# A change to a kernel

A Trainium2 kernel in raw Bass. Each change is traced through the code before it is run; then its result is given, and at the end why.

## The inputs

From the reference program:

~~~python
D_MODEL = 1024
BATCH = 1
SEQ = 256
DEPTH = 1
RET_HEADS = 4
RET_QK_DIM = 128
RET_V_DIM = 256
RET_CHUNK = 128
ROPE_BASE = 10000.0
MOBA_HEADS = 8
MOBA_HEAD_DIM = 128
MOBA_BLOCK = 256
MOBA_TOPK = 3
MOBA_Q_CHUNK = 16
D_FF = 2816
CONV_WIDTH = 3
NORM_EPS = 1e-6
RET_QK = RET_HEADS * RET_QK_DIM
RET_V = RET_HEADS * RET_V_DIM
MOBA_W = MOBA_HEADS * MOBA_HEAD_DIM
IN_SPLITS = (RET_QK, RET_QK, RET_V, RET_V, MOBA_W, MOBA_W, MOBA_W)
D_IN = RET_QK * 2 + RET_V * 2 + MOBA_W * 3
kernel_name = "hybrid_retention_moba_convffn"
_drawn_inputs = setup_inputs
def setup_inputs(seed: int = 0) -> dict:
    key = jax.random.key(seed)
    ks = jax.random.split(key, 18)
    f32 = jnp.float32
    def nrm(k, shape, fan_in):
        return jax.random.normal(k, shape, f32) * (fan_in ** -0.5)
    def gain(k, shape):
        return 1.0 + 0.02 * jax.random.normal(k, shape, f32)
    def small(k, shape):
        return 0.02 * jax.random.normal(k, shape, f32)
    L = DEPTH
    return {
        "x": jax.random.normal(ks[0], (BATCH, SEQ, D_MODEL), f32),
        "attn_norm": gain(ks[1], (L, D_MODEL)),
        "w_in": nrm(ks[2], (L, D_MODEL, D_IN), D_MODEL),
        "ret_norm_gain": gain(ks[3], (L, RET_V)),
        "ret_norm_bias": small(ks[4], (L, RET_V)),
        "moba_q_gain": gain(ks[5], (L, MOBA_HEAD_DIM)),
        "moba_k_gain": gain(ks[6], (L, MOBA_HEAD_DIM)),
        "w_ret_o": nrm(ks[7], (L, RET_V, D_MODEL), RET_V),
        "w_moba_o": nrm(ks[8], (L, MOBA_W, D_MODEL), MOBA_W),
        "w_gate": nrm(ks[9], (L, D_MODEL, 2 * D_MODEL), D_MODEL),
        "b_gate": small(ks[10], (L, 2 * D_MODEL)),
        "w_out": nrm(ks[11], (L, D_MODEL, D_MODEL), D_MODEL),
        "ffn_norm": gain(ks[12], (L, D_MODEL)),
        "w_up": nrm(ks[13], (L, D_MODEL, 2 * D_FF), D_MODEL),
        "conv_w": nrm(ks[14], (L, CONV_WIDTH, 2 * D_FF), CONV_WIDTH),
        "conv_b": small(ks[15], (L, 2 * D_FF)),
        "w_down": nrm(ks[16], (L, D_FF, D_MODEL), D_FF),
    }
def setup_inputs(seed=0):
    import zlib
    import numpy as np
    out = dict(_drawn_inputs(seed))
    spreads = {}
    factors = {'attn_norm': 3.532,
     'ret_norm_gain': 8.0,
     'ret_norm_bias': 8.0,
     'moba_q_gain': 8.0,
     'moba_k_gain': 8.0,
     'b_gate': 8.0,
     'ffn_norm': 12.365,
     'conv_b': 12.013}
    for name, (base, spread) in spreads.items():
        noise = np.random.default_rng([zlib.crc32(name.encode()), seed]).standard_normal(out[name].shape)
        drawn = base * np.exp(spread * noise) if base else spread * noise
        out[name] = __import__('jax').numpy.asarray(drawn.astype(out[name].dtype))
    for name, factor in factors.items():
        out[name] = (out[name] * factor).astype(out[name].dtype)
    return out
~~~

## The kernel

This version passes the check below. Parts that the changes do not touch are left out, as marked.

~~~python
import math
import numpy as np
import concourse.bass as bass
from concourse import mybir
from contextlib import ExitStack
P = 128
SEQ, D = 256, 1024
NT = SEQ // P
KT = D // P
RET_HEADS, RET_QK, RET_V = 4, 128, 256
MOBA_HEADS, HEAD = 8, 128
D_FF = 2816
# ... lines 13 to 15 left out
SLOTS = 4
# ... lines 17 to 23 left out
QK_SCALE = 1.0 / math.sqrt(HEAD)
MASKED = -3.0e38
(V_R0, V_R1, Q_R, K_R, G_R0, G_R1, Q_M0, Q_M1, K_M0, K_M1, V_M0, V_M1,
 GATE_R0, GATE_R1, RET_O0, RET_O1, GATE_M0, GATE_M1, MOBA_O0, MOBA_O1,
 OUT0, OUT1, UP0) = range(23)
TOKEN_BLOCKS = (V_R0, V_R1, Q_M0, Q_M1, K_M0, K_M1, V_M0, V_M1, OUT0, OUT1, UP0)
DOWN_FIRST_HALF = 2 * (UP0 + UP_BLOCKS)
OUT_PIECES = ((0, 0, 512), (0, 512, 1024), (1, 0, 512), (1, 512, 768), (1, 768, 1024))
HALVES = DOWN_FIRST_HALF + DOWN_HALVES
# ... lines 33 to 39 stand in the diff
    return UNITS[name][0] + j
COL_Q_GAIN, COL_K_GAIN, COL_RET_GAIN, COL_RET_BIAS, COL_GATE_BIAS, COL_CONV = 0, 1, 2, 10, 18, 34
CONV_COLS = 16 * UP_BLOCKS
COLS = COL_CONV + CONV_COLS
def hybrid_layer(nc, x, x_chan0, x_chan1, x_chan2, x_chan3, weights, gain_row_in, cols, ident_in, mask_in, rotary_in, decay_in, out):
    f32 = mybir.dt.float32
    f32r = mybir.dt.float32r
    u16 = mybir.dt.uint16
    ALU = mybir.AluOpType
# ... lines 49 to 51 left out
    with ExitStack() as ctx:
        def sb(name, shape, dt=f32):
            return ctx.enter_context(nc.sbuf_tensor(name, shape, dt))
        def sem(name):
            return ctx.enter_context(nc.semaphore(name))
        raw = [sb(f"w_raw{r}", [P, HALF_ELEMS]) for r in range(SLOTS)]
        inv_x = sb("inv_x", [P, 2])
        h_hi = sb("h_hi", [P, KT, SEQ], f32r)
        h_lo = sb("h_lo", [P, KT, SEQ], f32r)
        a_hi = sb("a_hi", [P, D_FF // P, SEQ], f32r)
        a_lo = sb("a_lo", [P, D_FF // P, SEQ], f32r)
# ... lines 63 to 79 left out
        area = sb("area", [P, 8192])
        x_head = sb("xs", [P, 2 * KT + 2048])
        w_pair = [w_pair0, w_pair1, w_pair2, w_pair3]
        xs, gain_col = x_head[:, 2 * KT:], x_head[:, 0:KT]
        ys = sb("ys", [P, 2048])
# ... lines 85 to 87 left out
        cos_t = area[:, 0:256]
        sin_t = area[:, 256:512]
        rotary = area[:, 0:512]
        decay = area[:, 512:2048]
        ret_t = area[:, 0:2048].rearrange("p (k s) -> p k s", k=KT)
        gates = area[:, 0:2048].rearrange("p (k s) -> p k s", k=KT)
        qr_t = area[:, 2048:3072].rearrange("p (h s) -> p h s", h=RET_HEADS)
        kr_t = area[:, 3072:4096].rearrange("p (h s) -> p h s", h=RET_HEADS)
        v_r = [part[:, KT:2 * KT, :].rearrange("p (t h) d -> p t h d", t=NT) for part in (a_hi, a_lo)]
        ret_p = [part[:, 0:6, :].rearrange("p k s -> p (k s)").rearrange("p (h s) -> p h s", h=RET_HEADS)
                 for part in (a_hi, a_lo)]
        qm_t = area[:, 2048:4096].rearrange("p (h s) -> p h s", h=MOBA_HEADS)
        km_t = area[:, 4096:6144].rearrange("p (h s) -> p h s", h=MOBA_HEADS)
        g_t = area[:, 6144:8192].rearrange("p (k s) -> p k s", k=KT)
        v_m = area[:, 6144:8192].rearrange("p (t d) -> p t d", t=NT)
        probs_t = area[:, 2048:5120].rearrange("p (h s) -> p h s", h=MOBA_HEADS)
        gain_row = area[:, 5120:6144]
        PAD = 2
        u_in = area[:, 0:2 * 4 * (PAD + SEQ)].rearrange("p (b m s) -> p b m s", b=2, m=4)
        conv = area[:, 2064:2064 + 2048].rearrange("p (b m s) -> p b m s", b=2, m=4)
        xg_hi, xg_lo = a_hi[:, 0:KT, :], a_lo[:, 0:KT, :]
        square_out = a_hi[:, 2 * KT:2 * KT + 4, :].rearrange("p k s -> p (k s)")
        square_out2 = a_lo[:, 2 * KT:2 * KT + 4, :].rearrange("p k s -> p (k s)")
        discard = a_hi[:, 2 * KT:2 * KT + 4, :].rearrange("p k (i c) -> p (k i) c", c=P)
        prod = area[:, 6144:7168].rearrange("p (b m s) -> p b m s", b=2, m=2)
        x_tok = xs[:, :].rearrange("p (t d) -> p t d", t=NT)
        x_t = xs[:, :].rearrange("p (k s) -> p k s", k=KT)
        hn_t = area[:, 2048:4096].rearrange("p (k s) -> p k s", k=KT)
        y_tok = ys[:, :].rearrange("p (t d) -> p t d", t=NT)
        qn = xs[:, :].rearrange("p (b t d) -> p b t d", b=2, t=NT)
        ret_probs = xs[:, 0:1536].rearrange("p (h s) -> p h s", h=4)
# ... lines 119 to 124 stand in the diff
                  for part in (area[:, 5120:6144], ys[:, 1024:2048])]
        bank = [ctx.enter_context(nc.psum_tensor(f"bank{i}", [P, 512], f32)) for i in range(8)]
        raw_loaded = [sem(f"raw_loaded{r}") for r in range(SLOTS)]
        head_loaded = {(n, q): raw_loaded[n] if q == cuts[-2] else sem(f"head_loaded{n}{q}")
                       for n, cuts in enumerate(HEAD_CUTS) for q in cuts[:-1]}
        x_chan_loaded = [sem(f"x_chan_loaded{c}") for c in range(len(X_PIECES))]
        xg_hi_ready = sem("xg_hi_ready")
        xg_lo_ready = sem("xg_lo_ready")
# ... lines 133 to 140 left out
        unit_made = sem("unit_made")
        unit_read = [sem(f"unit_read{k}") for k in range(4)]
# ... lines 143 to 157 left out
        gn_stats_ready = sem("gn_stats_ready")
        gn_rstd_ready = sem("gn_rstd_ready")
        sums_qk = sem("sums_qk")
        inv_qk_ready = sem("inv_qk_ready")
        ret_affine = sem("ret_affine")
        ret_gated = sem("ret_gated")
        ret_hi_ready = sem("ret_hi_ready")
        ret_split = sem("ret_split")
# ... lines 166 to 171 stand in the diff
        merged_split = sem("merged_split")
        out_summed = sem("out_summed")
        sums_x2 = sem("sums_x2")
        inv_x2_ready = sem("inv_x2_ready")
        xn2_ready = sem("xn2_ready")
        up_summed = sem("up_summed")
        h2_hi_ready = sem("h2_hi_ready")
        pads_ready = sem("pads_ready")
# ... lines 180 to 196 left out
        def ubank(u):
            return bank[4 + u % 4]
        def wait_unit_read(eng, u):
            eng.wait_ge(unit_read[u % 4], u // 4 + 1)
# ... lines 201 to 206 left out
        def w_parts(n, r=None):
            r = n % SLOTS if r is None else r
# ... lines 209 to 216 left out
        def _(sp):
            def load_quarters(n, q0):
                q1 = q0 + HEAD_CUTS[n][1]
                part = weights[n, 32 * q0:32 * q1, :].rearrange("g (s c) -> (g s) c", c=512 * (q1 - q0))
                sp.dma_start(raw[n][:, 512 * q0:512 * q1], part).then_inc(head_loaded[n, q0], 16)
            def load_x_chan(c, piece):
                k0, k1 = X_PIECES[c]
                a, z = 2 * KT + SEQ * k0 if k0 else 0, 2 * KT + SEQ * k1
                sp.dma_start(x_head[:, a:z], piece).then_inc(x_chan_loaded[c], 16)
# ... lines 226 to 236 left out
            for q in (0, 2):
                for n in (2, 3):
                    load_quarters(n, q)
                if q == 0:
                    for t in range(NT):
                        sp.dma_start(y_tok[:, t, :], x_view[:, t, :]).then_inc(x_loaded[t], 16)
            sp.dma_start(ident[:, :], ident_in).then_inc(ident_loaded, 16)
            for r in range(SLOTS):
                sp.wait_ge(lo_ready, r + 1)
                sp.dma_start(raw[r][:, :], weights[SLOTS + r]).then_inc(raw_loaded[r], 16)
                if r == 0:
                    sp.dma_start(rotary, rotary_in).then_inc(rotary_loaded, 16)
                if r == SLOTS - 1:
                    sp.dma_start(decay, decay_in).then_inc(tables_loaded, 16)
                    sp.dma_start(mask[:, :], mask_in).then_inc(tables_loaded, 16)
                    sp.dma_start(col[:, :], cols).then_inc(tables_loaded, 16)
            def turn_queries(q, t):
# ... lines 254 to 268 stand in the diff
            for n in range(SLOTS * (ROUNDS + 1), HALVES):
                sp.wait_ge(lo_ready, n - SLOTS + 1)
                sp.dma_start(raw[n % SLOTS][:, :], weights[n]).then_inc(raw_loaded[n % SLOTS], 16)
            for q, (t, c0, c1) in enumerate(OUT_PIECES):
                sp.wait_ge(out_ready, q + 1)
                sp.dma_start(out_view[:, t, c0:c1], y_tok[:, t, c0:c1]).then_inc(stored, 16)
            sp.wait_ge(stored, 16 * len(OUT_PIECES))
        @block.gpsimd
        def _(pool):
# ... lines 278 to 285 left out
            def split_words(q):
                for t in range(NT):
                    wait_bank_read(pool, Q_M0 + q, t)
                    if q:
                        pool.wait_ge(unit_made, unit("ret_t1", 1) + 1)
                    nc.gpsimd.tensor_copy(planes[q][:, t], qn[:, q, t].bitcast(u16).rearrange("p (c w) -> p w c", w=2))\
                        .then_inc(planes_ready, 1)
            nc.gpsimd.memset(w_parts(SLOTS - 1)[1][:, 0:P].bitcast(f32), 0.0).then_inc(zeros_ready, 1)
# ... lines 294 to 297 left out
            pool.wait_ge(gn_stats_ready, 1)
            inv_sqrt(gn_rstd[:, :], gn_mv[:, :, 1], 1.0, 8).then_inc(gn_rstd_ready, 1)
            for q in range(4):
                pool.wait_ge(sums_qk, 2 * (q + 1))
                inv_sqrt(inv_qk[:, q, :], ss_qk[:, q, :], 1.0 / HEAD, 8).then_inc(inv_qk_ready, 1)
                if q == 0:
                    split_words(0)
                    pool.wait_ge(tables_loaded, 48)
                    nc.gpsimd.tensor_tensor(col[:, COL_K_GAIN:COL_K_GAIN + 1], col[:, COL_K_GAIN:COL_K_GAIN + 1],
# ... lines 307 to 313 stand in the diff
                pool.wait_ge(sums_x2, 2 * t + 1)
                step(nc.gpsimd.tensor_scalar(inv_x2[:, t:t + 1], ss_x2[:, 2 * t:2 * t + 1], 1.0 / D, EPS,
                                             ALU.mult, ALU.add))
                pool.wait_ge(sums_x2, 2 * t + 2)
                step(nc.gpsimd.tensor_scalar(inv_x2[:, t:t + 1], ss_x2[:, 2 * t + 1:2 * t + 2], 1.0 / D,
                                             inv_x2[:, t:t + 1], ALU.mult, ALU.add))
                nc.gpsimd.tensor_tensor(inv_x2[:, t:t + 1], inv_x2[:, t:t + 1], neg_half[:, 0:1], ALU.pow)\
                    .then_inc(inv_x2_ready, 1)
        @block.tensor
        def _(pe):
# ... lines 324 to 327 left out
            def start_unit(name, j):
                u = unit(name, j)
                if u >= 4:
                    wait_unit_read(pe, u - 4)
                return ubank(u)
            def token_half(out_banks, n, tiles, first, last):
                hi, lo = (w.rearrange("p (k c) -> p k c", k=4) for w in w_parts(n))
                for kk, t in [(kk, t) for kk in range(4) for t in range(NT)]:
                    k = tiles[kk]
                    s_hi, s_lo = (part[:, k, P * t:P * t + P] for part in (h_hi, h_lo))
# ... lines 338 to 342 left out
            def value_products(k):
                for b in (V_R0, V_R1):
# ... lines 345 to 359 left out
                    for t in range(NT):
                        ins = mm(value_bank(b, t), xg_hi[:, k, P * t:P * t + P], lo, start=False, stop=(k == KT - 1))
# ... lines 362 to 371 left out
            def channel_half(banks, n, slot, r_hi, r_lo, h):
                hi, lo = (w.rearrange("p (k c) -> p k c", k=4) for w in w_parts(n, slot))
                for m in range(4):
                    o = banks[m // 2][:, SEQ * (m % 2):SEQ * (m % 2) + SEQ]
                    for kk in range(4):
# ... lines 377 to 380 left out
                        ins = mm(o, s_lo, r_hi[:, k, :], start=False, stop=(k == KT - 1 and m % 2 == 1))
                return ins
            def channel_block(b, r_hi, r_lo, between=None):
                for h in range(2):
                    n = 2 * b + h
                    pe.wait_ge(lo_ready, n + 1)
                    if b == G_R0:
                        pe.wait_ge(h_ready, h + 1)
                    if h == 0:
                        wait_bank_free(b)
                    channel_half([block_bank(b, 0), block_bank(b, 1)], n, n % SLOTS, r_hi, r_lo, h)\
                        .then_inc(half_used, 1)
                    if h == 0 and between:
                        between()
            def transposes(name, j, pieces):
                o = start_unit(name, j)
                for c, piece in enumerate(pieces):
                    ins = nc.tensor.transpose(o[:, P * c:P * c + P], piece, ident[:, :])
                ins.then_inc(unit_made, 1)
# ... lines 400 to 404 left out
            zeros = w_parts(SLOTS - 1)[1][:, 0:P]
# ... lines 406 to 411 left out
            def inv_rows():
# ... lines 413 to 418 left out
                ins.then_inc(unit_made, 1)
            def tail_ret_scores():
                for h in range(RET_HEADS):
# ... lines 422 to 426 left out
                    mm(o[:, SEQ:SEQ + P], kr_t[:, h, P:SEQ], qr_t[:, h, P:SEQ], start=False, stop=True)\
                        .then_inc(unit_made, 1)
# ... lines 429 to 433 left out
            def tail_ret_out():
                wait_bank_read(pe, V_R0, 1)
                wait_bank_read(pe, V_R1, 1)
                for h in range(RET_HEADS):
                    pe.wait_ge(ret_p_split, h + 1)
                    o = start_unit("ret_out", h)
                    v0, v1 = ([part[:, t, h, :] for part in v_r] for t in range(NT))
                    p0, p1, p2 = ([part[:, h, P * c:P * c + P] for part in ret_p] for c in range(3))
                    split_product(o[:, 0:RET_V], p0, v0, True, False)
                    split_product(o[:, RET_V:2 * RET_V], p1, v0, False, False)
                    split_product(o[:, RET_V:2 * RET_V], p2, v1, False, True).then_inc(unit_made, 1)
            def tail_ret_transpose(g):
                for j in range(2):
                    i = 2 * g + j
                    wait_unit_read(pe, unit("ret_out", i))
                    transposes(f"ret_t{g}", j,
                               [y_tok[:, t, P * k:P * k + P] for k in (2 * i, 2 * i + 1) for t in range(NT)])
            def tail_scores(g):
                for j in range(4):
                    h = 4 * g + j
                    if j == 0:
                        pe.wait_ge(queries_joined, 2 * g + 2)
                        wait_unit_read(pe, unit(f"k_m{g}", 1))
                    o = start_unit(f"scores{g}", j)
# ... lines 458 to 468 stand in the diff
                for j in range(2):
# ... lines 470 to 476 stand in the diff
                                 start=False, stop=(i == 1))
                    ins.then_inc(unit_made, 1)
            for k in range(KT):
                value_products(k)
                if k == 6:
                    inv_rows()
            channel_block(Q_R, xg_hi, xg_lo)
            channel_block(K_R, xg_hi, xg_lo)
            channel_block(G_R0, h_hi, h_lo)
            tail_ret_scores()
            channel_block(G_R1, h_hi, h_lo)
# ... lines 488 to 491 left out
            token_block(K_M0)
            tail_ret_transpose(1)
            token_block(K_M1)
            head_transposes("k_m0", K_M0, qn[:, 0])
            token_block(V_M0)
            head_transposes("k_m1", K_M1, qn[:, 1])
            token_block(V_M1)
            tail_scores(0)
# ... lines 500 to 511 stand in the diff
            channel_block(MOBA_O1, a_hi[:, KT:2 * KT], a_lo[:, KT:2 * KT])
            def one_tile(o, n, t, kh, first, last, after=None):
                hi, lo = (w.rearrange("p (k c) -> p k c", k=4) for w in w_parts(n))
                for kk in range(4):
                    k = 4 * kh + kk
                    s_hi, s_lo = (part[:, k, P * t:P * t + P] for part in (h_hi, h_lo))
                    mm(o, s_hi, hi[:, kk, :], start=(first and kk == 0), stop=False)
                    mm(o, s_hi, lo[:, kk, :], start=False, stop=False)
# ... lines 520 to 530 left out
            for t in range(NT):
                for q in range(4):
# ... lines 533 to 541 left out
                    elif t == 1:
# ... lines 543 to 545 left out
            for t in range(NT):
                wait_bank_read(pe, OUT0, t)
                o = block_bank(UP0, t)
                for h in range(2):
                    n = 2 * UP0 + h
                    pe.wait_ge(lo_ready, n + 1)
                    wait_unit_read(pe, unit(f"h2_t{t}", h))
# ... lines 553 to 556 left out
                    elif t == 1:
                        ins.then_inc(half_used, 1)
            def up_half(b, n, free, slot, jj, h):
# ... lines 560 to 562 left out
                channel_half([bank[2 * jj], bank[2 * jj + 1]], n, slot, h_hi, h_lo, h).then_inc(half_used, 1)
# ... lines 564 to 568 left out
            with pe.Fori(1, UP_BLOCKS // 2) as i:
# ... lines 570 to 574 left out
            for j in range(DOWN_HALVES):
# ... lines 576 to 580 left out
                if last:
                    for t, first, end in OUT_PIECES:
# ... lines 583 to 588 left out
                        for kk in range(2):
                            s_hi, s_lo = (a[:, 2 * j + kk, P * t:P * t + P] for a in (a_hi, a_lo))
# ... lines 591 to 595 left out
                for kk, t in [(kk, t) for kk in range(2) for t in range(NT)]:
                    k = 2 * j + kk
                    s_hi, s_lo = (a[:, k, P * t:P * t + P] for a in (a_hi, a_lo))
# ... lines 599 to 606 left out
        def _(act):
            A = nc.scalar.activation
            nc.scalar.preload_act_table(ACT.Square)
            def split(n, r=None, count=None):
                r = n % SLOTS if r is None else r
                act.wait_ge(raw_loaded[r], 16 * (n // SLOTS + 1) if count is None else count)
                if not isinstance(n, int) or n >= SLOTS:
                    act.wait_ge(half_used, n - (SLOTS - 1))
                A(w_parts(n, r)[0], raw[r][:, :], ACT.Copy).then_inc(hi_ready, 1)
            def split_quarter(n, q):
# ... lines 617 to 619 left out
                A(w_parts(n)[0][:, c], raw[n][:, c], ACT.Copy).then_inc(piece_hi, 1)
            def xg_high(k):
                A(xg_hi[:, k, :], x_t[:, k, :], ACT.Identity, scale=gain_col[:, k:k + 1]).then_inc(xg_hi_ready, 1)
            for c, (k0, k1) in enumerate(X_PIECES):
                act.wait_ge(x_chan_loaded[c], 16)
                for k in range(k0, k1):
# ... lines 626 to 628 left out
                    if k == 5:
                        for t, scratch in enumerate((square_out, square_out2)):
                            act.wait_ge(x_loaded[t], 16)
                            A(scratch, y_tok[:, t, :], ACT.Square, accum_out=ss_x[:, t:t + 1]).then_inc(sums_x[t], 1)
            def copy_block(b, dst):
                for t in range(NT):
                    act.wait_ge(half_used, 2 * b + 2)
                    A(dst(t), block_bank(b, t)[:, :], ACT.Copy).then_inc(bank_read[b % 2], 1)
            def ret_values_high(b):
                for t in range(NT):
# ... lines 639 to 641 left out
                    A(v_r[0][:, t, h:h + 2, :], value_bank(b, t).rearrange("p (h d) -> p h d", h=2), ACT.Identity,
                      scale=inv_x[:, t:t + 1]).then_inc(v_hi_ready, 1)
            def ret_probs_high():
                for h in range(RET_HEADS):
                    wait_unit_read(act, unit("ret_scores", h))
                    A(ret_p[0][:, h, :], ret_probs[:, h, :], ACT.Copy).then_inc(ret_p_hi_ready, 1)
            def h_high():
                for kh in range(2):
# ... lines 650 to 652 left out
                    else:
                        wait_unit_read(act, unit("inv_row", 0))
                    A(h_hi[:, k, :], hn_t[:, k, :], ACT.Copy).then_inc(h_hi_ready, 1)
            def keys_read(g):
                act.wait_ge(gains_ready, 1)
                act.wait_ge(queries_joined, 2)
                for t in range(NT):
                    u = unit(f"k_m{g}", t)
                    act.wait_ge(unit_made, u + 1)
                    A(km_t[:, 4 * g:4 * g + 4, P * t:P * t + P], ubank(u)[:, :].rearrange("p (h s) -> p h s", h=4),
                      ACT.Identity, scale=col[:, COL_K_GAIN:COL_K_GAIN + 1]).then_inc(unit_read[u % 4], 1)
            def silu_gates(b):
                act.wait_ge(half_used, 2 * b + 2)
                for j in range(2):
                    k = 4 * (b - G_R0) + 2 * j
                    A(g_t[:, k:k + 2, :], block_bank(b, j)[:, :].rearrange("p (m s) -> p m s", m=2), ACT.Silu)\
                        .then_inc(bank_read[b % 2], 1)
            def square_heads(b):
# ... lines 671 to 673 left out
                for t in range(NT):
                    for h in range(4):
                        ins = A(discard[:, 4 * t + h, :], block_bank(b, t)[:, HEAD * h:HEAD * h + HEAD], ACT.Square,
                                accum_out=ss_qk[:, b - Q_M0, 4 * t + h:4 * t + h + 1])
                    ins.then_inc(sums_qk, 1)
            def sigmoid_gates(b, first, bias):
                act.wait_ge(half_used, 2 * b + 2)
                for j in range(2):
                    if first == GATE_M0:
                        wait_bank_read(act, RET_O1, 1)
                    for i in range(2):
                        k = 4 * (b - first) + 2 * j + i
                        c = COL_GATE_BIAS + bias + k
                        ins = A(gates[:, k, :], block_bank(b, j)[:, SEQ * i:SEQ * i + SEQ], ACT.Sigmoid,
                                bias=col[:, c:c + 1])
                    ins.then_inc(bank_read[b % 2], 1)
            def ret_read(g):
                for j in range(2):
                    u = unit(f"ret_t{g}", j)
                    act.wait_ge(unit_made, u + 1)
                    for i in range(2):
                        k = 4 * g + 2 * j + i
                        ins = A(ret_t[:, k, :], ubank(u)[:, SEQ * i:SEQ * i + SEQ], ACT.Identity,
                                scale=col[:, COL_RET_GAIN + k:COL_RET_GAIN + k + 1],
                                bias=col[:, COL_RET_BIAS + k:COL_RET_BIAS + k + 1])
                    ins.then_inc(unit_read[u % 4], 1)
                for j in range(2 * g, 2 * g + 2):
                    act.wait_ge(ret_gated, j + 1)
                    A(a_hi[:, 2 * j:2 * j + 2, :], ret_t[:, 2 * j:2 * j + 2, :], ACT.Copy).then_inc(ret_hi_ready, 1)
            def exps(g):
                act.wait_ge(neg_max_ready, g + 1)
                for j in range(4):
                    for c, (lo_c, hi_c) in enumerate(((0, P), (P, P + SEQ))):
                        i = 8 * g + 2 * j + c
# ... lines 708 to 718 stand in the diff
                    k = KT + 4 * g + 2 * j
                    act.wait_ge(unit_made, u + 1)
                    A(a_hi[:, k:k + 2, :], ubank(u)[:, :].rearrange("p (m s) -> p m s", m=2), ACT.Copy)\
                        .then_inc(attn_hi_ready, 1)
            def merged_high(b):
                for j in range(2):
                    i = 2 * (b - MOBA_O0) + j
                    act.wait_ge(merged_ready, i + 1)
                    A(h_hi[:, 2 * i:2 * i + 2, :], merged[:, 2 * i:2 * i + 2, :], ACT.Copy).then_inc(merged_hi_ready, 1)
            def square_x2(t, c):
                wait_bank_read(act, OUT0 + c, t)
                A(y_tok[:, t, 512 * c:512 * c + 512], x_tok[:, t, 512 * c:512 * c + 512], ACT.Square,
                  accum_out=ss_x2[:, 2 * t + c:2 * t + c + 1]).then_inc(sums_x2, 1)
            def h2_high(t):
                for kh in range(2):
                    u = unit(f"h2_t{t}", kh)
                    act.wait_ge(unit_made, u + 1)
                    A(h_hi[:, 4 * kh:4 * kh + 4, P * t:P * t + P],
                      ubank(u)[:, :].rearrange("p (k s) -> p k s", k=4), ACT.Copy).then_inc(h2_hi_ready, 1)
            def up_tok_read(t):
# ... lines 739 to 742 left out
                A(y_tok[:, t, 0:512], block_bank(UP0, t)[:, :], ACT.Copy).then_inc(up_tok_ready, 1)
            first = {
                V_R1: lambda: (ret_values_high(V_R0), ret_values_high(V_R1)),
                G_R0: lambda: silu_gates(G_R0), G_R1: lambda: silu_gates(G_R1),
                Q_M0: lambda: square_heads(Q_M0),
                Q_M1: lambda: square_heads(Q_M1), K_M0: lambda: square_heads(K_M0),
                K_M1: lambda: (keys_read(0), square_heads(K_M1)),
                V_M0: lambda: (keys_read(1),
                               copy_block(V_M0, lambda t: v_m[:, t, 0:512])),
# ... lines 752 to 759 stand in the diff
            second = {
                V_R1: h_high, G_R0: ret_probs_high,
# ... lines 762 to 768 stand in the diff
                    split(2 * b + 4)
                first.get(b, lambda: None)()
                if b != MOBA_O1:
                    split(2 * b + 4)
                second.get(b, lambda: None)()
                split(2 * b + 5)
            square_x2(0, 0)
            square_x2(0, 1)
            split(2 * UP0)
# ... lines 778 to 786 left out
            def up_read(jj, used, conv_before, read, conv_col):
# ... lines 788 to 790 left out
                for j in range(2):
                    A(u_in[:, jj, 2 * j:2 * j + 2, PAD:PAD + SEQ],
                      bank[2 * jj + j][:, :].rearrange("p (m s) -> p m s", m=2), ACT.Copy)
                    for i in range(2):
                        m = 2 * j + i
                        ins = A(conv[:, jj, m, :], bank[2 * jj + j][:, SEQ * i:SEQ * i + SEQ], ACT.Identity,
# ... lines 797 to 799 left out
            def up_silu(jj, read):
                act.wait_ge(conv_gate_done, read)
                A(conv[:, jj, 0:2, :], conv[:, jj, 0:2, :], ACT.Silu).then_inc(silu_done, 1)
            def up_high(jj, k, ready):
                act.wait_ge(prod_ready, ready)
                A(a_hi[:, k, :], prod[:, jj, :, :], ACT.Copy).then_inc(a_hi_ready, 1)
            def up_chan_read():
                for t in range(NT):
# ... lines 808 to 810 left out
                    u = unit("up_chan", t)
                    act.wait_ge(unit_made, u + 1)
                    A(u_in[:, 0, :, PAD + P * t:PAD + P * t + P], ubank(u)[:, :].rearrange("p (m s) -> p m s", m=4),
                      ACT.Copy).then_inc(up_in_ready, 1)
                act.wait_ge(up_in_ready, NT)
                for j in range(2):
                    for m in (2 * j, 2 * j + 1):
                        c = COL_CONV + 4 * m
                        ins = A(conv[:, 0, m, :], u_in[:, 0, m, PAD:PAD + SEQ], ACT.Identity,
# ... lines 820 to 829 left out
            with act.Fori(1, UP_BLOCKS // 2) as i:
                for jj in range(2):
# ... lines 832 to 834 left out
                    split(i * 4 + (2 * UP0 + 4 + r), r, i * 16 + 16 * ((2 * UP0 + 4) // SLOTS + 1))
                    up_high(jj, bass.ds(i * 4 + 2 * jj, 2), i * 2 + (jj + 1))
                    r = 2 * jj + 1
                    split(i * 4 + (2 * UP0 + 4 + r), r, i * 16 + 16 * ((2 * UP0 + 4) // SLOTS + 1))
# ... lines 839 to 845 left out
        def _(dve):
# ... lines 847 to 854 left out
            def split(n, r=None):
                r = n % SLOTS if r is None else r
# ... lines 857 to 869 left out
            def scale_tables():
                u = unit("inv_row", 0)
                dve.wait_ge(unit_made, u + 1)
                dve.wait_ge(rotary_loaded, 16)
                for table in (cos_t, sin_t):
                    ins = tt(table, table, ubank(u)[:, 0:SEQ], ALU.mult)
                step(ins)
            def normalise():
                u = unit("inv_row", 0)
                for k in range(KT):
                    ins = stt(out=hn_t[:, k, :], in0=x_t[:, k, :], scalar=gain_col[:, k:k + 1], in1=ubank(u)[:, 0:SEQ],
# ... lines 881 to 883 left out
                ins.then_inc(unit_read[u % 4], 1)
            def h_low():
                for kh in range(2):
                    k = slice(4 * kh, 4 * kh + 4)
                    dve.wait_ge(h_hi_ready, kh + 1)
                    tt(h_lo[:, k, :], hn_t[:, k, :], h_hi[:, k, :].bitcast(f32), ALU.subtract).then_inc(h_ready, 1)
# ... lines 890 to 900 left out
            def sine_parts(j):
                return ys[:, 512 * j:512 * j + 512].rearrange("p (h s) -> p h s", h=2)
# ... lines 903 to 919 left out
            def decays():
                dve.wait_ge(tables_loaded, 48)
                for h in range(RET_HEADS):
                    u = unit("ret_scores", h)
                    dve.wait_ge(unit_made, u + 1)
                    tt(ret_probs[:, h, :], ubank(u)[:, 0:3 * P], decay[:, 3 * P * h:3 * P * h + 3 * P], ALU.mult)\
                        .then_inc(unit_read[u % 4], 1)
# ... lines 927 to 938 left out
            def group_stats():
                for h in range(RET_HEADS):
                    dve.wait_ge(unit_made, unit("ret_out", h) + 1)
                    for t in range(NT):
                        ins = nc.vector.bn_stats(gn_stats[:, 2 * h + t, :],
                                                 ubank(unit("ret_out", h))[:, RET_V * t:RET_V * t + RET_V])
# ... lines 945 to 949 left out
            def group_norm():
                dve.wait_ge(gn_rstd_ready, 1)
                for h in range(RET_HEADS):
                    u = unit("ret_out", h)
                    for t in range(NT):
                        i = 2 * h + t
                        ins = ts(y_tok[:, t, RET_V * h:RET_V * h + RET_V], ubank(u)[:, RET_V * t:RET_V * t + RET_V],
                                 gn_mv[:, i, 0:1], gn_rstd[:, i:i + 1], ALU.subtract, ALU.mult)
                    ins.then_inc(unit_read[u % 4], 1)
# ... lines 959 to 968 left out
            def join_words(q, t):
                dve.wait_ge(queries_turned[q][t], 16)
                dst = qm_t[:, 4 * q:4 * q + 4, P * t:P * t + P].bitcast(u16)
                nc.vector.tensor_copy(dst.rearrange("p h (s w) -> p w h s", w=2), turned[q][:, t])\
                    .then_inc(queries_joined, 1)
            def ret_gate(g):
                for j in range(2 * g, 2 * g + 2):
                    wait_unit_read(dve, unit(f"ret_t{g}", j % 2))
                    k = slice(2 * j, 2 * j + 2)
                    tt(ret_t[:, k, :], ret_t[:, k, :], g_t[:, k, :], ALU.mult).then_inc(ret_gated, 1)
            def ret_low(g):
                for j in range(2 * g, 2 * g + 2):
                    k = slice(2 * j, 2 * j + 2)
                    dve.wait_ge(ret_hi_ready, j + 1)
                    tt(a_lo[:, k, :], ret_t[:, k, :], a_hi[:, k, :].bitcast(f32), ALU.subtract).then_inc(ret_split, 1)
            def masked_max(g):
                for j in range(4):
                    u = unit(f"scores{g}", j)
                    dve.wait_ge(unit_made, u + 1)
                    for c, (lo_c, hi_c) in enumerate(((0, P), (P, P + SEQ))):
                        i = 8 * g + 2 * j + c
                        ins = nc.vector.tensor_tensor_reduce(
                            out=probs[g][:, j, lo_c:hi_c], in0=ubank(u)[:, lo_c:hi_c],
                            in1=mask[:, 2 * P - (hi_c - lo_c):2 * P], scale=1.0, scalar=MASKED,
                            op0=ALU.add, op1=ALU.max, accum_out=row_max[:, i:i + 1])
                    ins.then_inc(unit_read[u % 4], 1)
                wait_unit_read(dve, unit(f"scores{g}", 3))
                ts(neg_max[:, 8 * g:8 * g + 8], row_max[:, 8 * g:8 * g + 8], -QK_SCALE, None, ALU.mult)\
                    .then_inc(neg_max_ready, 1)
            def normalise_probs(g):
                dve.wait_ge(exp_done, g + 1)
                step(nc.vector.reciprocal(inv_sum[:, 8 * g:8 * g + 8], row_sum[:, 8 * g:8 * g + 8]))
                for j in range(4):
                    for c, (lo_c, hi_c) in enumerate(((0, P), (P, P + SEQ))):
                        i = 8 * g + 2 * j + c
# ... lines 1004 to 1009 stand in the diff
                    k = slice(KT + 4 * g + 2 * j, KT + 4 * g + 2 * j + 2)
                    dve.wait_ge(attn_hi_ready, 2 * g + j + 1)
                    tt(a_lo[:, k, :], ubank(u)[:, :].rearrange("p (m s) -> p m s", m=2), a_hi[:, k, :].bitcast(f32),
                       ALU.subtract).then_inc(unit_read[u % 4], 1)
# ... lines 1014 to 1020 stand in the diff
                    k = slice(4 * (b - RET_O0) + 2 * j, 4 * (b - RET_O0) + 2 * j + 2)
                    tt(merged[:, k, :], block_bank(b, j)[:, :].rearrange("p (m s) -> p m s", m=2), gates[:, k, :],
                       ALU.mult).then_inc(bank_read[b % 2], 1)
                wait_bank_read(dve, b, 1)
            def gate_moba(b):
                dve.wait_ge(half_used, 2 * b + 2)
                if b == MOBA_O0:
                    wait_bank_read(dve, GATE_M0, 1)
                    wait_bank_read(dve, GATE_M1, 1)
# ... lines 1030 to 1040 left out
                def low(j):
                    i, k = parts(j)
                    dve.wait_ge(merged_hi_ready, i + 1)
                    tt(h_lo[:, k, :], merged[:, k, :], h_hi[:, k, :].bitcast(f32), ALU.subtract)\
# ... lines 1045 to 1068 left out
            def h2_low(t):
                for kh in range(2):
                    u = unit(f"h2_t{t}", kh)
                    dve.wait_ge(h2_hi_ready, 2 * t + kh + 1)
                    part = (slice(None), slice(4 * kh, 4 * kh + 4), slice(P * t, P * t + P))
                    tt(h_lo[part], ubank(u)[:, :].rearrange("p (k s) -> p k s", k=4), h_hi[part].bitcast(f32),
                       ALU.subtract).then_inc(unit_read[u % 4], 1)
            first = {
                V_R1: lambda: (ret_values_low(V_R0), ret_values_low(V_R1)),
# ... lines 1078 to 1084 stand in the diff
                V_R0: lambda: (scale_tables(), normalise()), V_R1: h_low,
                G_R0: ret_probs_low,
                G_R1: group_norm,
                Q_M0: lambda: qk_norm(Q_M0), Q_M1: lambda: (qk_norm(Q_M1), ret_gate(0), ret_low(0)),
                K_M0: lambda: (qk_norm(K_M0), ret_gate(1), ret_low(1)),
                K_M1: lambda: qk_norm(K_M1),
                V_M1: lambda: normalise_probs(0), GATE_R0: lambda: normalise_probs(1),
                RET_O0: lambda: gate_ret(RET_O0),
            }
            for b in range(OUT0):
                if b == MOBA_O1:
                    split(2 * b + 4)
                first.get(b, lambda: None)()
                if b != MOBA_O1:
# ... lines 1099 to 1104 stand in the diff
                    rotate_sums(Q_R)
            residual(0, 0)
            residual(0, 1)
            normalise2(0)
            split(2 * UP0)
            split(2 * UP0 + 1)
            residual(1, 0)
            h2_low(0)
            residual(1, 1)
# ... lines 1114 to 1135 left out
            def up_low(jj, k, ready):
                dve.wait_ge(a_hi_ready, ready)
                tt(a_lo[:, k, :], prod[:, jj, :, :], a_hi[:, k, :].bitcast(f32), ALU.subtract).then_inc(a_split, 1)
# ... lines 1139 to 1150 left out
            with dve.Fori(1, UP_BLOCKS // 2) as i:
# ... lines 1152 to 1214 left out
    return rotary, decay, mask, np.eye(P, dtype=np.float32)
def kernel(x, attn_norm, w_in, ret_norm_gain, ret_norm_bias, moba_q_gain, moba_k_gain, w_ret_o, w_moba_o,
# ... lines 1217 to 1223 left out
    x_chan = a["x"][0].T.reshape(KT, P, SEQ).transpose(1, 0, 2).reshape(P, KT * SEQ)
    arrays = {
        "x": a["x"][0],
        "x_chan0": np.concatenate([_columns(a["attn_norm"][0]), np.zeros((P, KT), np.float32), x_chan[:, 0:SEQ]], 1),
# ... lines 1228 to 1244 left out
~~~

## The check

Each version is built for the chip and then run in the instruction-level simulator with its race detector on. The run must end, and the outputs must be finite and agree with the reference within bounds. A version can fail by a data race, a semaphore race, a deadlock, NaN or inf, wrong values, a read of memory that it has not written, or a refusal by the build. The simulator fills memory that was never written with NaN and refuses most reads of bytes that still belong to an earlier tile. The race detector takes semaphore waits and drains, with what follows from them, as order. Queue order serves between TensorE's matmuls and transposes, except in the row-tile case below; on another engine it does not order a compute instruction's write after an earlier compute instruction's read, whatever the distance. It also counts as data races, when nothing orders them, two engines on one PSUM bank and 32-partition quadrant, reads included; two matmuls from different row tiles of one tiling mode into one bank and quadrant; and two Pool instructions in which different Q7 cores both read or both write the same 16 partitions, the cores being counted from each operand's start partition. A wait on an engine's compute instruction covers its earlier compute instructions. Most reads of SBUF or PSUM bytes last written under another tensor's name are refused, padding included.

## Change 1, to the kernel above

~~~diff
--- before.py
+++ after.py
@@ -33,7 +33,7 @@
 UNITS = {}
 for _name, _count in (("inv_row", 1), ("ret_scores", 4), ("ret_out", 4), ("ret_t0", 2),
                       ("ret_t1", 2), ("k_m0", 2), ("k_m1", 2), ("scores0", 4), ("scores1", 4),
-                      ("probs0", 4), ("moba_out0", 2), ("probs1", 4), ("moba_out1", 2), ("h2_t0", 2), ("h2_t1", 2),
+                      ("moba_out0", 2), ("moba_out1", 2), ("h2_t0", 2), ("h2_t1", 2),
                       ("up_chan", 2)):
     UNITS[_name] = (sum(c for _, c in UNITS.values()), _count)
 def unit(name, j):
@@ -119,6 +119,10 @@
         probs = [xs[:, 0:1536].rearrange("p (h s) -> p h s", h=4),
                  ys[:, 0:1536].rearrange("p (h s) -> p h s", h=4)]
         merged = ys[:, :].rearrange("p (k s) -> p k s", k=KT)
+        PAIR = 2 * 3 * P
+        pair_planes = [[area[:, 3584:3584 + PAIR], area[:, 5120:5120 + PAIR]], [xs[:, 0:PAIR], area[:, 5120:5120 + PAIR]]]
+        pair_turned = [[area[:, 4352:4352 + PAIR], area[:, 2048:2048 + PAIR]],
+                       [xs[:, PAIR:2 * PAIR], area[:, 3584:3584 + PAIR]]]
         planes = [part.bitcast(u16).rearrange("p (t w c) -> p t w c", t=NT, w=2)
                   for part in (area[:, 4096:5120], ys[:, 0:1024])]
         turned = [part.bitcast(u16).rearrange("p (t w h s) -> p t w h s", t=NT, w=2, h=4)
@@ -166,6 +170,9 @@
         neg_max_ready = sem("neg_max_ready")
         exp_done = sem("exp_done")
         probs_ready = sem("probs_ready")
+        pair_planes_ready = sem("pair_planes_ready")
+        pair_was_turned = [[sem(f"pair_was_turned{g}{j}") for j in range(2)] for g in range(2)]
+        pairs_joined = sem("pairs_joined")
         attn_hi_ready = sem("attn_hi_ready")
         merged_ready = sem("merged_ready")
         merged_hi_ready = sem("merged_hi_ready")
@@ -254,15 +261,25 @@
                 sp.wait_ge(planes_ready, 2 * q + t + 1)
                 sp.dma_start(turned[q][:, t].rearrange("p w h s -> p (w h) s"),
                              planes[q][:, t].rearrange("p w c -> p (w c)"), transpose=True)                    .then_inc(queries_turned[q][t], 16)
+            def turn_pairs(g):
+                for j in range(2):
+                    sp.wait_ge(pair_planes_ready, 2 * g + j + 1)
+                    if g:
+                        sp.wait_ge(pair_was_turned[0][0], 16)
+                    sp.dma_start(pair_turned[g][j].bitcast(u16).rearrange("p (b s) -> p b s", s=P),
+                                 pair_planes[g][j].bitcast(u16), transpose=True).then_inc(pair_was_turned[g][j], 16)
+            LAST_TURN = 2 * GATE_R1 + 9
             ROUNDS = (HALVES - SLOTS) // SLOTS
             TURN_FIRST = 2 * Q_M0 + 9
             TURNS = {TURN_FIRST: (0, 0), TURN_FIRST + 2: (0, 1), TURN_FIRST + 4: (1, 0), TURN_FIRST + 6: (1, 1)}
-            for n in range(2 * SLOTS, TURN_FIRST + 7):
+            for n in range(2 * SLOTS, LAST_TURN + 1):
                 sp.wait_ge(lo_ready, n - SLOTS + 1)
                 sp.dma_start(raw[n % SLOTS][:, :], weights[n]).then_inc(raw_loaded[n % SLOTS], 16)
                 if n in TURNS:
                     turn_queries(*TURNS[n])
-            with sp.Fori((TURN_FIRST + 7) // SLOTS - 1, ROUNDS) as i:
+                if n in (LAST_TURN - 2, LAST_TURN):
+                    turn_pairs(1 - (LAST_TURN - n) // 2)
+            with sp.Fori((LAST_TURN + 1) // SLOTS - 1, ROUNDS) as i:
                 for r in range(SLOTS):
                     sp.wait_ge(lo_ready, i * SLOTS + (r + 1))
                     sp.dma_start(raw[r][:, :], weights[i * SLOTS + (r + SLOTS)]).then_inc(raw_loaded[r], 16)
@@ -307,7 +324,19 @@
                                             col[:, COL_Q_GAIN:COL_Q_GAIN + 1], ALU.mult).then_inc(gains_ready, 1)
                 if q == 2:
                     split_words(1)
-            pool.wait_ge(unit_made, unit("probs0", 3) + 1)
+            pool.wait_ge(unit_made, unit("scores1", 3) + 1)
+            for g in range(2):
+                for j in range(2):
+                    pool.wait_ge(probs_ready, 4 * g + 2 * j + 2)
+                    if g and j:
+                        pool.wait_ge(pair_was_turned[0][1], 16)
+                    elif g:
+                        pool.wait_ge(pair_planes_ready, 2)
+                    part = (ys if g else xs)[:, PAIR * j:PAIR * j + PAIR]
+                    nc.gpsimd.tensor_copy(pair_planes[g][j].bitcast(u16).rearrange("p (w c) -> p w c", w=2),
+                                          part.bitcast(u16).rearrange("p (c w) -> p w c", w=2))\
+                        .then_inc(pair_planes_ready, 1)
+            pool.wait_ge(pairs_joined, 4)
             pool.dma_start(x_tok, x_view).then_inc(x_again, 16)
             pool.dma_start(gain_row, gain_row_in.partition_broadcast(P)).then_inc(gain2_loaded, 16)
             for t in range(NT):
@@ -458,11 +487,8 @@
                     mm(o[:, 0:P], qm_t[:, h, 0:P], km_t[:, h, 0:P], start=True, stop=False)
                     mm(o[:, P:P + SEQ], qm_t[:, h, P:SEQ], km_t[:, h, :], start=False, stop=True)\
                         .then_inc(unit_made, 1)
-            def tail_probs(g):
-                for j in range(4):
-                    pe.wait_ge(probs_ready, 4 * g + j + 1)
-                    transposes(f"probs{g}", j, [probs[g][:, j, P * c:P * c + P] for c in range(3)])
             def tail_moba_out(g):
+                pe.wait_ge(pairs_joined, 2 * g + 2)
                 if g == 0:
                     wait_bank_read(pe, V_M0, 1)
                     wait_bank_read(pe, V_M1, 1)
@@ -470,7 +496,6 @@
                     o = start_unit(f"moba_out{g}", j)
                     for i in range(2):
                         h = 4 * g + 2 * j + i
-                        wait_unit_read(pe, unit(f"probs{g}", 2 * j + i))
                         v0, v1 = (v_m[:, t, HEAD * h:HEAD * h + HEAD] for t in range(NT))
                         mm(o[:, SEQ * i:SEQ * i + SEQ], v0, probs_t[:, h, 0:SEQ], start=(i == 0), stop=False)
                         ins = mm(o[:, SEQ * i + P:SEQ * i + SEQ], v1, probs_t[:, h, SEQ:SEQ + P],
@@ -500,12 +525,10 @@
             channel_block(GATE_R0, h_hi, h_lo)
             tail_scores(1)
             channel_block(GATE_R1, h_hi, h_lo)
-            tail_probs(0)
             pe.wait_ge(ret_split, 4)
-            channel_block(RET_O0, a_hi, a_lo, lambda: tail_moba_out(0))
-            tail_probs(1)
-            channel_block(RET_O1, a_hi, a_lo, lambda: tail_moba_out(1))
-            channel_block(GATE_M0, h_hi, h_lo)
+            channel_block(RET_O0, a_hi, a_lo)
+            channel_block(RET_O1, a_hi, a_lo, lambda: tail_moba_out(0))
+            channel_block(GATE_M0, h_hi, h_lo, lambda: tail_moba_out(1))
             channel_block(GATE_M1, h_hi, h_lo)
             wait_unit_read(pe, unit("moba_out1", 1))
             channel_block(MOBA_O0, a_hi[:, KT:2 * KT], a_lo[:, KT:2 * KT])
@@ -708,11 +731,6 @@
                         ins = A(probs[g][:, j, lo_c:hi_c], probs[g][:, j, lo_c:hi_c], ACT.Exp, scale=QK_SCALE,
                                 bias=neg_max[:, i:i + 1], accum_out=row_sum[:, i:i + 1])
                 ins.then_inc(exp_done, 1)
-            def probs_read(g):
-                for j in range(4):
-                    u = unit(f"probs{g}", j)
-                    act.wait_ge(unit_made, u + 1)
-                    A(probs_t[:, 4 * g + j, :], ubank(u)[:, 0:3 * P], ACT.Copy).then_inc(unit_read[u % 4], 1)
             def attn_read(g):
                 for j in range(2):
                     u = unit(f"moba_out{g}", j)
@@ -752,8 +770,8 @@
                 V_M1: lambda: copy_block(V_M1, lambda t: v_m[:, t, 512:1024]),
                 GATE_R0: lambda: exps(1),
                 GATE_R1: lambda: sigmoid_gates(GATE_R1, GATE_R0, 0),
-                RET_O0: lambda: (attn_read(0), probs_read(1)), RET_O1: lambda: attn_read(1),
-                GATE_M0: lambda: sigmoid_gates(GATE_M0, GATE_M0, KT),
+                RET_O1: lambda: attn_read(0),
+                GATE_M0: lambda: (attn_read(1), sigmoid_gates(GATE_M0, GATE_M0, KT)),
                 GATE_M1: lambda: sigmoid_gates(GATE_M1, GATE_M0, KT),
                 MOBA_O0: lambda: merged_high(MOBA_O0), MOBA_O1: lambda: merged_high(MOBA_O1),
             }
@@ -762,7 +780,6 @@
                 Q_M1: lambda: ret_read(0), K_M0: lambda: ret_read(1),
                 V_M1: lambda: exps(0),
                 GATE_R0: lambda: sigmoid_gates(GATE_R0, GATE_R0, 0),
-                GATE_R1: lambda: probs_read(0),
             }
             for b in range(OUT0):
                 if b == MOBA_O1:
@@ -1004,6 +1021,16 @@
                         ins = ts(probs[g][:, j, lo_c:hi_c], probs[g][:, j, lo_c:hi_c], inv_sum[:, i:i + 1], None,
                                  ALU.mult)
                     ins.then_inc(probs_ready, 1)
+            def join_pairs(g):
+                for j in (1, 0):
+                    dve.wait_ge(pair_was_turned[g][j], 16)
+                    if j == 0:
+                        dve.wait_ge(pairs_joined, 2 * g + 1)
+                    nc.vector.tensor_copy(
+                        probs_t[:, 4 * g + 2 * j:4 * g + 2 * j + 2, :].bitcast(u16)
+                        .rearrange("p h (s w) -> p w h s", w=2),
+                        pair_turned[g][j].bitcast(u16).rearrange("p (w h s) -> p w h s", w=2, h=2))\
+                        .then_inc(pairs_joined, 1)
             def attn_low(g):
                 for j in range(2):
                     u = unit(f"moba_out{g}", j)
@@ -1014,7 +1041,7 @@
             def gate_ret(b):
                 dve.wait_ge(half_used, 2 * b + 2)
                 if b == RET_O0:
-                    dve.wait_ge(unit_made, unit("probs1", 3) + 1)
+                    dve.wait_ge(pair_planes_ready, 4)
                     wait_bank_read(dve, GATE_R0, 1)
                     wait_bank_read(dve, GATE_R1, 1)
                 for j in range(2):
@@ -1078,7 +1105,7 @@
                 Q_R: lambda: rotate(Q_R), K_R: lambda: (rotate(K_R), rotate_sums(K_R)),
                 G_R0: decays, G_R1: group_stats,
                 V_M1: lambda: masked_max(0), GATE_R0: lambda: masked_max(1),
-                RET_O0: lambda: attn_low(0), RET_O1: lambda: (gate_ret(RET_O1), attn_low(1)),
+                RET_O1: lambda: (gate_ret(RET_O1), attn_low(0)), GATE_M0: lambda: attn_low(1),
                 MOBA_O0: lambda: gate_moba(MOBA_O0), MOBA_O1: lambda: gate_moba(MOBA_O1),
             }
             second = {
@@ -1099,6 +1126,8 @@
                     split(2 * b + 4)
                 second.get(b, lambda: None)()
                 split(2 * b + 5)
+                if b in (GATE_R1, RET_O0):
+                    join_pairs(b - GATE_R1)
                 if Q_M1 <= b <= V_M0:
                     join_words(*divmod(b - Q_M1, 2))
                 if b == Q_R:
~~~

### Trace

1. Hunks in order.
   - UNITS drops probs0 and probs1.
   - New views pair_planes and pair_turned lie in area and xs, with PAIR = 768 floats.
   - New semaphores: pair_planes_ready, pair_was_turned[g][j], pairs_joined.
   - SP gains turn_pairs, and its unrolled load loop runs to LAST_TURN.
   - Pool copies probabilities into word planes, then waits pairs_joined 4 before reloading xs and gain_row.
   - PE loses tail_probs; tail_moba_out waits pairs_joined and moves to RET_O1 and GATE_M0.
   - ACT loses probs_read; attn_read moves one block later.
   - DVE gains join_pairs after GATE_R1 and RET_O0, gate_ret waits pair_planes_ready 4, and attn_low moves.

2. Unit numbers. scores0 is 17..20, scores1 21..24, moba_out0 25,26, moba_out1 27,28, h2_t0 29,30. For u = 25, `unit_read[u % 4]` at 25//4+1 = 7 counts units 1, 5, 9, 13, 17, 21, 25: seven increments. Four units vanish before moba_out0 and four more before moba_out1, so banks are unchanged. start_unit for 25..28 waits for 21..24, which masked_max(1) releases. Numbers agree.

3. SP loop. LAST_TURN = 2·13+9 = 35. n runs 8..35, and Fori starts at 36//4−1 = 8, so its first load is weights[8·4+4] = 36 with wait lo_ready 33, equal to 36−4+1. No half is skipped or repeated. At n = 33, `1 - (LAST_TURN - n) // 2` gives 0; at n = 35 it gives 1.

4. Is the transpose layout right? A plane is `p (w c)`, w=2, c=768: 1536 u16 columns, twelve blocks of 128. The output is [P,12,128], the form turn_queries uses with eight. Block b = 6w+3h+c. The join views the result as w=2, h=2, s=384 and writes `p h (s w) -> p w h s`. So probs_t[p,h,128c+s] receives both halves of probs[s,h,128c+p], as the removed PE transposes gave. Source and destination are 2-byte and 128 partitions. xs begins 16 floats (64 bytes) into x_head, and other starts are multiples of 32 bytes, meeting the Trainium skill's DMA page on the X-bar. All transposes issue from SP, one stream. Values and operands hold.

5. Pool, g=0. It waits unit_made 25 first.
   - j=0 waits probs_ready 2, reads xs[0:768], writes area 3584:4352.
   - j=1 waits 4, reads xs[768:1536], writes area 5120:5888.

   Those bytes were qm_t and km_t. Could PE still read them? The last reader is scores1, covered by unit_made 25. Earlier query planes and turned words were consumed before queries_joined 4, on which PE's tail_scores(1) waited. Ordered.

6. SP, g=0. Area 3584 goes to 4352:5120 after pair_planes_ready 1; 5120 goes to 2048:2816 after 2. Both targets are old query/key bytes, released through Pool's wait on scores1.

7. DVE join_pairs(0). j=1 reads 2048:2816 and writes 2816:3584. Then j=0 reads 4352:5120 and writes 2048:2816, over the j=1 source. Its `dve.wait_ge(pairs_joined, 2 * g + 1)` is 1, so j=1 has finished.

8. Pool, g=1. j=0 waits probs_ready 6 and pair_planes_ready 2, reads ys[0:768] and writes xs[0:768]; both Pool reads of xs are therefore done. j=1 waits probs_ready 8 and `pair_was_turned[0][1]` 16, so plane 5120:5888 has been consumed when it is rewritten.

9. SP, g=1. pair_planes_ready 3 shows xs[768:1536] has been read (increment 2), so xs[0:768] may be turned into it. The second turns 5120:5888 into 3584:4352, whose old contents were the source of the [0][0] transpose; `sp.wait_ge(pair_was_turned[0][0], 16)` covers that.

10. DVE join_pairs(1), j=1: it reads 3584:4352 and writes 4352:5120, the bytes join_pairs(0) j=0 read on DVE. There is no pairs_joined 2 wait here, and DVE queue order does not serve for write after read. Does another wait cover it? Between them, block RET_O0 runs gate_ret(RET_O0), whose products increment `bank_read[b % 2]` and whose last line is `wait_bank_read(dve, b, 1)`. That waits on a DVE instruction later than the join, so the join's read is covered. This is the narrowest spot, and that line closes it. j=0 then waits pairs_joined 3, reads xs[768:1536] and overwrites 3584:4352, which j=1 read.

11. Consumers. moba_out(0) waits pairs_joined 2 and reads heads 0..3 (2048:3584), untouched by g=1 writes. moba_out(1) waits 4. Pool's x_again into xs and gain_row into 5120:6144 wait pairs_joined 4; that count follows all four turns and the last xs read.

12. merged reuses ys. Removed was DVE's wait on probs1; `dve.wait_ge(pair_planes_ready, 4)` replaces it, after both Pool reads of ys 0:1536. ACT's exps(1) precede them through exp_done and probs_ready.

13. Deadlock, traced by block.
    - DVE block 12: masked_max(1), split 28, normalise_probs(1) (probs_ready 8), split 29.
    - SP n=33 needs lo_ready 30, split 29, so Pool's g=0 planes can complete and be turned.
    - DVE block 13: splits 30, 31, then join_pairs(0), which needs only n=33's turns.
    - SP n=35 needs lo_ready 32, split 31, already before that join.
    - ACT split 32 waits half_used 29 (RET_O0's first half); split 33 waits 30. PE reaches both without pairs_joined.
    - DVE block 14: gate_ret needs half_used 30 and planes 4; Pool's last needs pair_was_turned[0][1], available. Split 33 uses the load issued before turn_pairs(0). join_pairs(1) needs no PE result.
    - PE: half 30, moba_out(0), half 31, half 32, moba_out(1), half 33. lo_ready 33 and 34 are splits 32 and 33, both by DVE block 14.
    - ACT's attn_read(0) opens block 15, before split 34, which half 34 alone needs. attn_read(1) opens block 16 likewise; its units follow half 32.

    No cycle appears.

14. Removed waits. PE's probs unit_read waits protected probs_t and ACT's copies; pairs_joined takes over probs_t. The V_M bank waits remain in moba_out(0). The `wait_unit_read(pe, unit("moba_out1", 1))` before MOBA_O0 still orders attn_low(1). attn_low waits attn_hi_ready, so ACT and DVE do not share a unit's bank at once.

15. Neighbours and legality. Pool and DVE copies are u16 SBUF to SBUF, with at most three free dims; Pool touches no PSUM. u16 values stay below 2^24, so the fp32 path is exact. Any remaining use of unit("probs…") in omitted lines cannot be seen.

16. Weighing: no fault was found. The riskiest access is join_pairs(1)'s first write over 4352:5120, closed by `wait_bank_read(dve, b, 1)` in gate_ret. The forecast is a pass; leftover doubt lies in omitted lines.

Verdict before the run: it passes the check (chance of passing: 85 in 100).

### Result

The version passed the check. It also gave the right result on a Trainium2 chip.

## Why change 1 passed

A near version failed with a data race:

~~~text
RaceCondition: Single-core race (core 0)
WRITE(xs) without proper synchronization with prior op READ(xs) which is Pool instruction #27, but this WRITE is only synchronized with Pool instructions through #26.
Prior Instruction I-264 :  PL TensorCopy wait:S[probs_ready]>=2 out=[dt.uint16@area_set+7168:[[16384, 128], [1, 1536]]] in=[dt.uint16@xs_set+32:[[4128, 128], [1, 2], [2, 768]]]  update:S[pair_planes_ready]++1
Current Instruction I-268 :  PL TensorCopy wait:S[probs_ready]>=6 out=[dt.uint16@xs_set+32:[[4128, 128], [1, 1536]]] in=[dt.uint16@ys_set:[[4096, 128], [1, 2], [2, 768]]]  update:S[pair_planes_ready]++1
~~~

From that version to this one:

~~~diff
--- before.py
+++ after.py
@@ -331,4 +331,6 @@
                     if g and j:
                         pool.wait_ge(pair_was_turned[0][1], 16)
+                    elif g:
+                        pool.wait_ge(pair_planes_ready, 2)
                     part = (ys if g else xs)[:, PAIR * j:PAIR * j + PAIR]
                     nc.gpsimd.tensor_copy(pair_planes[g][j].bitcast(u16).rearrange("p (w c) -> p w c", w=2),
@@ -1023,4 +1025,6 @@
                 for j in (1, 0):
                     dve.wait_ge(pair_was_turned[g][j], 16)
+                    if j == 0:
+                        dve.wait_ge(pairs_joined, 2 * g + 1)
                     nc.vector.tensor_copy(
                         probs_t[:, 4 * g + 2 * j:4 * g + 2 * j + 2, :].bitcast(u16)
~~~

The place most easily broken is the reuse of `xs[:, 0:PAIR]`. For g=0, j=0 the Pool copy reads it as probabilities; for g=1, j=0 another Pool copy writes it as `pair_planes[1][0]`. Both run on Pool. The check's rule decides: outside TensorE, queue order does not put a compute instruction's write after an earlier compute instruction's read, so a wait or an explicit drain must.

The near version lacked `elif g: pool.wait_ge(pair_planes_ready, 2)`. It also lacked `dve.wait_ge(pairs_joined, 2 * g + 1)` in `join_pairs`, which orders the j=0 write after the j=1 read on DVE (step 7); the message shown does not concern that pair. The message names the Pool pair: I-264 reads `xs_set+32` and writes `area_set+7168` (u16 units, so float 3584, which is `pair_planes[0][0]`). I-268 waits only `probs_ready` 6 and writes `xs_set+32`. `probs_ready` comes from DVE and says nothing of Pool's finished reads, hence "only synchronized with Pool instructions through #26" while the read is #27.

In the passing version both g=0 copies increment `pair_planes_ready`, and reaching 2 shows that both have finished before I-268's counterpart starts.

The next narrowest reuse is 4352:5120, read by `join_pairs(0)` and written by `join_pairs(1)`. Between them `gate_ret(RET_O0)` ends in `wait_bank_read(dve, b, 1)`, a wait on a later DVE instruction, which covers the earlier read. A version without that line was not run.

The trace in hindsight. The forecast was right. Step 8 decided the case: it found the `xs[0:768]` overwrite and closed it with `pair_planes_ready` 2, the wait whose absence the near version's message reports. Step 10 found the less visible reuse of 4352:5120 and closed it by a wait in another function. Unit numbers 17 to 28, the Fori start at 8 with first load 36, and the split and half counts recount as written. Step 15 left possible uses of the removed units in omitted lines open; the pass settles that for the build and the simulator. The separately reported chip result supports the transpose layout of step 4.

To carry over. When a change makes a Pool or DVE copy write a buffer that an earlier copy on the same engine read, look for a wait or an explicit drain that covers that read's completion; a wait on the producer of the new data does not serve unless that producer is a later compute instruction of the same engine, or its engine had before it waited for something that covers the read.
